# A change to a kernel

A Trainium2 kernel in Tile for eight cores. Each change is traced through the code before it is run; then its result is given, and at the end why.

## The reference

~~~python
import jax, jax.numpy as jnp
from jax import lax
import numpy as np
D_MODEL = 1024
BATCH = 1
SEQ = 2048
DEPTH = 1
CHUNK = 64
N_META = 16
META_PAD = CHUNK - N_META
MIX_WIDTH = D_MODEL
SWA_WIDTH = MIX_WIDTH // 2
GLA_WIDTH = MIX_WIDTH - SWA_WIDTH
SWA_HEAD_DIM = 64
SWA_Q_HEADS = SWA_WIDTH // SWA_HEAD_DIM
SWA_KV_HEADS = 2
SWA_GROUP = SWA_Q_HEADS // SWA_KV_HEADS
WINDOW = 128
WINDOW_CHUNKS = WINDOW // CHUNK
GLA_HEADS = 4
GLA_V_DIM = GLA_WIDTH // GLA_HEADS
GLA_K_DIM = GLA_V_DIM // 2
GLA_GATE_RANK = 16
GLA_GATE_NORMALIZER = 16.0
D_FF = -(-8 * D_MODEL // (3 * 256)) * 256
RMS_EPS = 1e-6
NEG_INF = -1e30
IN_SPLITS = (
    SWA_Q_HEADS * SWA_HEAD_DIM,
    SWA_KV_HEADS * SWA_HEAD_DIM,
    SWA_KV_HEADS * SWA_HEAD_DIM,
    GLA_HEADS * GLA_K_DIM,
    GLA_HEADS * GLA_K_DIM,
    GLA_HEADS * GLA_V_DIM,
    GLA_WIDTH,
    GLA_GATE_RANK,
)
IN_WIDTH = sum(IN_SPLITS)
kernel_name = "hymba_gla_swa_sink_hybrid"
def rms_norm(x, w):
    xf = x.astype(jnp.float32)
    y = xf * lax.rsqrt(jnp.mean(xf * xf, axis=-1, keepdims=True) + RMS_EPS)
    return (y * w.astype(jnp.float32)).astype(x.dtype)
def swa_sink_attention(q, k, v, sinks, valid):
    B, L = q.shape[0], q.shape[1]
    nc = L // CHUNK
    qb = q.reshape(B, nc, CHUNK, SWA_KV_HEADS, SWA_GROUP, SWA_HEAD_DIM)
    kb = k.reshape(B, nc, CHUNK, SWA_KV_HEADS, SWA_HEAD_DIM)
    vb = v.reshape(B, nc, CHUNK, SWA_KV_HEADS, SWA_HEAD_DIM)
    vmask = valid.reshape(nc, CHUNK)
    cidx = jnp.arange(nc)
    keys = [jnp.broadcast_to(kb[:, :1], kb.shape)]
    vals = [jnp.broadcast_to(vb[:, :1], vb.shape)]
    masks = [(cidx >= WINDOW_CHUNKS)[:, None] & vmask[0][None, :]]
    for off in range(WINDOW_CHUNKS - 1, -1, -1):
        pad = ((0, 0), (off, 0), (0, 0), (0, 0), (0, 0))
        keys.append(jnp.pad(kb, pad)[:, :nc])
        vals.append(jnp.pad(vb, pad)[:, :nc])
        masks.append(jnp.pad(vmask, ((off, 0), (0, 0)))[:nc] & (cidx >= off)[:, None])
    keys = jnp.concatenate(keys, axis=2)
    vals = jnp.concatenate(vals, axis=2)
    mask = jnp.concatenate(masks, axis=1)
    scale = SWA_HEAD_DIM ** -0.5
    s = jnp.einsum('bnqhgd,bnkhd->bnhgqk', qb, keys).astype(jnp.float32) * scale
    s = jnp.where(mask[None, :, None, None, None, :], s, NEG_INF)
    sink = sinks.astype(jnp.float32).reshape(SWA_KV_HEADS, SWA_GROUP)[None, None, :, :, None]
    m = jnp.maximum(jnp.max(s, axis=-1), sink)
    p = jnp.exp(s - m[..., None])
    denom = jnp.sum(p, axis=-1) + jnp.exp(sink - m)
    p = p / denom[..., None]
    o = jnp.einsum('bnhgqk,bnkhd->bnqhgd', p.astype(vals.dtype), vals)
    return o.reshape(B, L, SWA_Q_HEADS * SWA_HEAD_DIM)
def chunk_causal_gla(q, k, v, log_a, valid):
    B, L = q.shape[0], q.shape[1]
    nc = L // CHUNK
    vm = valid[None, :, None, None]
    k = jnp.where(vm, k.astype(jnp.float32), 0.0)
    log_a = jnp.where(vm, log_a, 0.0)
    qc = q.astype(jnp.float32).reshape(B, nc, CHUNK, GLA_HEADS, GLA_K_DIM) * (GLA_K_DIM ** -0.5)
    kc = k.reshape(B, nc, CHUNK, GLA_HEADS, GLA_K_DIM)
    vc = v.astype(jnp.float32).reshape(B, nc, CHUNK, GLA_HEADS, GLA_V_DIM)
    la = log_a.reshape(B, nc, CHUNK, GLA_HEADS, GLA_K_DIM)
    cum = jnp.cumsum(la, axis=2)
    total = cum[:, :, -1]
    kdec = kc * jnp.exp(total[:, :, None] - cum)
    U = jnp.einsum('bncht,bnchv->bnhtv', kdec, vc)
    G = jnp.exp(total)
    def step(S, inp):
        g, u = inp
        S = g[..., None] * S + u
        return S, S
    S0 = jnp.zeros((B, GLA_HEADS, GLA_K_DIM, GLA_V_DIM), jnp.float32)
    _, S_all = lax.scan(step, S0, (jnp.moveaxis(G, 1, 0), jnp.moveaxis(U, 1, 0)))
    S_all = jnp.moveaxis(S_all, 0, 1)
    o = jnp.einsum('bncht,bnhtv->bnchv', qc, S_all)
    return o.reshape(B, L, GLA_HEADS, GLA_V_DIM)
def setup_float32(seed: int = 0) -> dict:
    key = jax.random.key(0)
    ks = jax.random.split(key, 16)
    f32 = jnp.float32
    nrm = lambda k, shape, s: jax.random.normal(k, shape, f32) * s
    return {
        "x": nrm(ks[0], (BATCH, SEQ, D_MODEL), 1.0),
        "meta_tokens": nrm(ks[1], (N_META, D_MODEL), 1.0),
        "norm1_w": 1.0 + nrm(ks[2], (DEPTH, D_MODEL), 0.01),
        "w_in": nrm(ks[3], (DEPTH, D_MODEL, IN_WIDTH), D_MODEL ** -0.5),
        "gla_gate_w2": nrm(ks[4], (DEPTH, GLA_GATE_RANK, GLA_HEADS * GLA_K_DIM), GLA_GATE_RANK ** -0.5),
        "gla_gate_b": nrm(ks[5], (DEPTH, GLA_HEADS * GLA_K_DIM), 0.1),
        "gla_norm_w": 1.0 + nrm(ks[6], (DEPTH, GLA_V_DIM), 0.01),
        "swa_sinks": nrm(ks[7], (DEPTH, SWA_Q_HEADS), 0.5),
        "w_out": nrm(ks[8], (DEPTH, MIX_WIDTH, D_MODEL), MIX_WIDTH ** -0.5),
        "norm2_w": 1.0 + nrm(ks[9], (DEPTH, D_MODEL), 0.01),
        "w_gate": nrm(ks[10], (DEPTH, D_MODEL, D_FF), D_MODEL ** -0.5),
        "w_up": nrm(ks[11], (DEPTH, D_MODEL, D_FF), D_MODEL ** -0.5),
        "w_down": nrm(ks[12], (DEPTH, D_FF, D_MODEL), D_FF ** -0.5),
        "final_norm_w": 1.0 + nrm(ks[13], (D_MODEL,), 0.01),
    }
def reference_float32(x, meta_tokens, norm1_w, w_in, gla_gate_w2, gla_gate_b, gla_norm_w,
              swa_sinks, w_out, norm2_w, w_gate, w_up, w_down, final_norm_w):
    B = x.shape[0]
    meta = jnp.broadcast_to(meta_tokens[None].astype(x.dtype), (B, N_META, D_MODEL))
    h = jnp.concatenate([jnp.zeros((B, META_PAD, D_MODEL), x.dtype), meta, x], axis=1)
    L = h.shape[1]
    valid = jnp.arange(L) >= META_PAD
    bounds = np.cumsum(IN_SPLITS)[:-1].tolist()
    for l in range(DEPTH):
        hn = rms_norm(h, norm1_w[l])
        proj = hn @ w_in[l]
        sq, sk, sv, gq, gk, gv, gg, glr = jnp.split(proj, bounds, axis=-1)
        swa_out = swa_sink_attention(
            sq.reshape(B, L, SWA_Q_HEADS, SWA_HEAD_DIM),
            sk.reshape(B, L, SWA_KV_HEADS, SWA_HEAD_DIM),
            sv.reshape(B, L, SWA_KV_HEADS, SWA_HEAD_DIM),
            swa_sinks[l], valid)
        gate_logit = (glr @ gla_gate_w2[l] + gla_gate_b[l]).astype(jnp.float32)
        log_a = (jax.nn.log_sigmoid(gate_logit) / GLA_GATE_NORMALIZER).reshape(B, L, GLA_HEADS, GLA_K_DIM)
        gla_o = chunk_causal_gla(
            gq.reshape(B, L, GLA_HEADS, GLA_K_DIM),
            gk.reshape(B, L, GLA_HEADS, GLA_K_DIM),
            gv.reshape(B, L, GLA_HEADS, GLA_V_DIM),
            log_a, valid)
        gla_o = rms_norm(gla_o, gla_norm_w[l]).reshape(B, L, GLA_WIDTH).astype(hn.dtype)
        gla_out = gla_o * jax.nn.silu(gg)
        mix = jnp.concatenate([swa_out.astype(hn.dtype), gla_out], axis=-1) @ w_out[l]
        h = h + mix
        hn2 = rms_norm(h, norm2_w[l])
        h = h + (jax.nn.silu(hn2 @ w_gate[l]) * (hn2 @ w_up[l])) @ w_down[l]
    return rms_norm(h[:, META_PAD + N_META:], final_norm_w)
_drawn_inputs = setup_float32
def setup_float32(seed=0):
    import zlib
    import numpy as np
    out = dict(_drawn_inputs(seed))
    spreads = {}
    factors = {'norm1_w': 6.058,
     'gla_gate_b': 2.77,
     'gla_norm_w': 8.0,
     'swa_sinks': 8.0,
     'norm2_w': 8.0,
     'final_norm_w': 5.49}
    for name, (base, spread) in spreads.items():
        noise = np.random.default_rng([zlib.crc32(name.encode()), seed]).standard_normal(out[name].shape)
        drawn = base * np.exp(spread * noise) if base else spread * noise
        out[name] = __import__('jax').numpy.asarray(drawn.astype(out[name].dtype))
    for name, factor in factors.items():
        out[name] = (out[name] * factor).astype(out[name].dtype)
    return out
def setup_inputs():
    return {k: jnp.asarray(v).astype(jnp.bfloat16) for k, v in setup_float32(0).items()}
def reference(**inputs):
    out = reference_float32(**{k: v.astype(jnp.float32) for k, v in inputs.items()})
    return jax.tree.map(lambda v: v.astype(jnp.bfloat16), out)
~~~

## The kernel

This version passes the check below.

~~~python
import numpy as np
import ml_dtypes
import concourse.bass as bass
import concourse.tile as tile
from concourse import mybir
from concourse.libnrt import (
    PhysicalAddress,
    get_dma_mask_from_physical,
    logical_to_physical_core_id,
)
BF = mybir.dt.bfloat16
F32 = mybir.dt.float32
ACT = mybir.ActivationFunctionType
ALU = mybir.AluOpType
AX = mybir.AxisListType
ENG = mybir.EngineType
GROUPS = [list(range(8))]
EPS = 1e-6
NEG = -1e30
DFF = 2816
NFF = DFF // 128
NKV = 336
def input_shard_spec():
    return {}
def _tables():
    core = np.zeros((8, 88), np.float32)
    for r in range(8):
        core[r, 0] = NEG if r == 0 else 0.0
        for j in range(9):
            src = -1 if j == 8 else j
            core[r, 1 + j] = 1.0 if src < r else 0.0
            for i in range(8):
                core[r, 16 + 8 * j + i] = 1.0 if src < i < r else 0.0
    c = np.zeros((128, 400), np.float32)
    c[:, 0:128] = np.eye(128)
    a = np.arange(128)
    c[:, 128:256] = ((a[:, None] > a[None, :]) & (a[:, None] // 64 == a[None, :] // 64)) / 16.0
    c[:, 256:384] = 1.0
    for tt in range(2):
        for n in range(4):
            ch = 2 * tt + a // 64
            c[:, 384 + 8 * tt + n] = (ch == n) / 16.0
            c[:, 384 + 8 * tt + 4 + n] = (ch <= n) / 16.0
    return core, c.astype(ml_dtypes.bfloat16)
def kernel(tc, ins, outs):
    nc = tc.nc
    out = outs[0]
    x = ins["x"]
    w_in = ins["w_in"]
    core_np, const_np = _tables()
    core_d = nc.inline_tensor(core_np, name="core_tab")
    const_d = nc.inline_tensor(const_np, name="const_tab")
    from contextlib import ExitStack
    es = ExitStack()
    with es:
        cp = es.enter_context(tc.tile_pool(name="cp", bufs=1))
        wp = es.enter_context(tc.tile_pool(name="wp", bufs=1))
        wr = es.enter_context(tc.tile_pool(name="wr", bufs=6))
        sp = es.enter_context(tc.tile_pool(name="sp", bufs=2))
        pm = es.enter_context(tc.tile_pool(name="pm", bufs=4, space=bass.MemoryType.PSUM))
        pa = es.enter_context(tc.tile_pool(name="pa", bufs=2, space=bass.MemoryType.PSUM))
        pt = es.enter_context(tc.tile_pool(name="pt", bufs=2, space=bass.MemoryType.PSUM))
        p1 = tc.tile_pool(name="p1", bufs=1)
        ph1 = p1.__enter__()
        def mm_bank(shape, dt=F32):
            return pm.tile(shape, dt, name="mmb", tag="mmb")
        pid = nc.sync.partition_id()
        x0 = cp.tile([128, 2, 1024], BF, name="x0")
        x2 = ph1.tile([80, 1024], BF, name="x2")
        const = cp.tile([128, 400], BF, name="const")
        core = cp.tile([128, 88], F32, name="core")
        wrow = ph1.tile([1, 128], BF, name="wrow")
        n1 = ph1.tile([128, 1024], BF, name="n1")
        n2 = cp.tile([128, 1024], BF, name="n2")
        nf = cp.tile([128, 1024], BF, name="nf")
        for tt in range(2):
            nc.sync.dma_start(out=x0[:, tt, :], in_=x[0, bass.ds(pid * 256 + tt * 128, 128), :])
        nc.sync.dma_start(out=x2[16:80, :], in_=x[0, bass.ds((pid * 256 + 1984) % 2048, 64), :])
        nc.scalar.dma_start(out=n1[:], in_=ins["norm1_w"][0, :].partition_broadcast(128))
        nc.scalar.dma_start(out=const[:], in_=const_d[:, :])
        nc.scalar.dma_start(out=wrow[:], in_=ins["gla_norm_w"][:, :])
        nc.scalar.dma_start(out=x2[0:16, :], in_=ins["meta_tokens"][:, :])
        wi = w_in[0].rearrange("(k p) c -> p k c", p=128)
        wC = wp.tile([128, 8, 768], BF, name="wC", offset=0)
        wR = wp.tile([128, 8, 16], BF, name="wR", offset=12288)
        wA = wp.tile([128, 8, 768], BF, name="wA", offset=12544)
        wG = wp.tile([128, 8, 512], BF, name="wG", offset=24832)
        wQ = wp.tile([128, 8, 256], BF, name="wQ", offset=33024)
        for k0 in range(0, 8, 4):
            nc.sync.dma_start(out=wC[:, k0 : k0 + 4, :], in_=wi[:, k0 : k0 + 4, 0:768])
        nc.sync.dma_start(out=wR[:], in_=wi[:, :, 2304:2320])
        sk_bf = ph1.tile([128, 4], BF, name="sk_bf")
        sview = ins["swa_sinks"].rearrange("o (g r h) -> r o g h", g=2, r=2)
        for r_ in range(2):
            nc.gpsimd.dma_start(
                out=sk_bf[64 * r_ : 64 * r_ + 64, :].rearrange("p (g h) -> p g h", g=2),
                in_=sview[r_].to_broadcast([64, 2, 2]),
            )
        w2a = ph1.tile([17, 256], BF, name="w2a")
        nc.gpsimd.dma_start(out=w2a[0:16, :], in_=ins["gla_gate_w2"][0])
        nc.gpsimd.dma_start(out=w2a[16:17, :], in_=ins["gla_gate_b"][:, :])
        for k0 in range(0, 8, 4):
            nc.sync.dma_start(out=wA[:, k0 : k0 + 4, :], in_=wi[:, k0 : k0 + 4, 1024:1792])
        nc.sync.dma_start(out=core[:], in_=core_d[bass.ds(pid, 1), :].to_broadcast([128, 88]))
        wM = ph1.tile([128, 8, 192], BF, name="wM")
        w2m = ph1.tile([17, 128], BF, name="w2m")
        mp = pid // 4
        nc.sync.dma_start(out=wM[:, :, 0:128], in_=wi[:, :, bass.ds(mp * 128 + 1024, 128)])
        for h in range(2):
            nc.sync.dma_start(
                out=wM[:, :, 128 + 32 * h : 160 + 32 * h],
                in_=wi[:, :, bass.ds(mp * 256 + (pid % 4) * 32 + (1280 + 128 * h), 32)],
            )
        nc.sync.dma_start(out=w2m[0:16, :], in_=ins["gla_gate_w2"][0][:, bass.ds(mp * 128, 128)])
        nc.sync.dma_start(out=w2m[16:17, :], in_=ins["gla_gate_b"][:, bass.ds(mp * 128, 128)])
        nc.sync.dma_start(out=wG[:], in_=wi[:, :, 1792:2304])
        nc.sync.dma_start(out=wQ[:], in_=wi[:, :, 768:1024])
        nc.sync.dma_start(out=n2[:], in_=ins["norm2_w"][0, :].partition_broadcast(128))
        nc.sync.dma_start(out=nf[:], in_=ins["final_norm_w"][:].partition_broadcast(128))
        ident = const[:, 0:128]
        mstr = const[:, 128:256]
        ones = const[:, 256:384]
        epst = cp.tile([128, 1], F32, name="epst")
        nc.vector.memset(epst[:], EPS)
        nc.scalar.preload_act_table_set("natural_log_exp_and_others")
        wz = ph1.tile([128, 512], BF, name="wz")
        nc.vector.memset(wz[:], 0.0)
        wps0 = mm_bank([128, 512])
        def keep_warm(n):
            for _ in range(n):
                nc.tensor.matmul(wps0[:], wz[:, 0:128], wz[:], start=True, stop=True)
        warmup = tc.manual_schedule(engines={ENG.PE})
        warmup.__enter__()
        keep_warm(22)
        mhalf = cp.tile([128, 1], F32, name="mhalf")
        nc.vector.memset(mhalf[:], -0.5)
        hnT = ph1.tile([128, 8, NKV], BF, name="hnT")
        def rstd_of(cols, np_):
            v = sp.tile([128, 1], F32, name="fv", tag="fv", bufs=4)
            if len(cols) == 1:
                nc.vector.tensor_scalar(v[:np_], cols[0], EPS, None, ALU.add)
            else:
                nc.vector.scalar_tensor_tensor(v[:np_], cols[0], EPS, cols[1], ALU.add, ALU.add)
                for c in cols[2:]:
                    nc.vector.tensor_tensor(v[:np_], v[:np_], c, ALU.add)
            r = sp.tile([128, 1], F32, name="rstd", tag="rstd", bufs=4)
            nc.gpsimd.tensor_tensor(r[:np_], v[:np_], mhalf[:np_], ALU.pow)
            return r
        def meansq(src, np_, eng):
            ss = sp.tile([128, 1], F32, name="ss", tag="ss", bufs=4)
            junk = sp.tile([128, 1024], BF, name="junk", tag="junk")
            if eng == "act":
                nc.scalar.activation(junk[:np_], src, ACT.Square, scale=1.0 / 32, accum_out=ss[:np_])
            else:
                nc.vector.scalar_tensor_tensor(
                    junk[:np_], src, 1.0 / 1024, src, ALU.mult, ALU.mult, accum_out=ss[:np_]
                )
            return ss
        def norm_transpose(dst, src, r, w, np_, both, fill=0):
            xn = sp.tile([128, 1024], BF, name="xn", tag="xn")
            for h in range(2):
                cs = slice(512 * h, 512 * h + 512)
                nc.vector.scalar_tensor_tensor(xn[:np_, cs], src[:, cs], r[:np_], w[:np_, cs], ALU.mult, ALU.mult)
                ps = pt.tile([128, 8, 128], BF, name="trp", tag="trp")
                for k in range(4):
                    nc.tensor.transpose(
                        ps[:, k, :np_], xn[:np_, 512 * h + 128 * k : 512 * h + 128 * k + 128], ident[:np_, :np_]
                    )
                keep_warm(fill)
                if h and both:
                    nc.vector.tensor_copy(dst[:, 4:8, :], ps[:, 0:4, :np_])
                else:
                    nc.scalar.copy(dst[:, 4 * h : 4 * h + 4, :], ps[:, 0:4, :np_])
        for t in range(3):
            src, np_, c0 = (x0[:, t, :], 128, 80 + 128 * t) if t < 2 else (x2[:], 80, 0)
            ss = meansq(src, np_, "act")
            r = rstd_of([ss[:np_]], np_)
            norm_transpose(hnT[:, :, c0 : c0 + np_], src, r, n1, np_, t == 2, 1)
        warmup.__exit__(None, None, None)
        glrT = ph1.tile([17, NKV], BF, name="glrT")
        tc.keep_in_program_order(nc.gpsimd.memset(glrT[:], 1.0))
        kz = []
        for tt in range(2):
            t = ph1.tile([128, 2, 2, 2, 128], BF, name=f"kz{tt}")
            nc.vector.memset(t[:], 0.0)
            kz.append(t)
        kzm = ph1.tile([16, 2, 128], BF, name="kzm")
        nc.vector.memset(kzm[:], 0.0)
        kT = ph1.tile([128, 2, 2, NKV], BF, name="kT")
        nc.vector.memset(kT[:], 0.0)
        vwin = ph1.tile([128, 4, 2, 2, 128], BF, name="vwin")
        tc.keep_in_program_order(nc.gpsimd.memset(vwin[:], 0.0))
        vmeta = ph1.tile([128, 2, 128], BF, name="vmeta")
        tc.keep_in_program_order(nc.gpsimd.memset(vmeta[:], 0.0))
        gqz = ph1.tile([128, 2, 2, 256], BF, name="gqz")
        tc.keep_in_program_order(nc.gpsimd.memset(gqz[:], 0.0))
        gqd = ph1.tile([128, 2, 2, 256], BF, name="gqd")
        tc.keep_in_program_order(nc.gpsimd.memset(gqd[:], 0.0))
        pbuf = []
        for i in range(4):
            t = ph1.tile([128, 320], BF, name=f"pbuf{i}")
            tc.keep_in_program_order(nc.gpsimd.memset(t[:, 145:160], 0.0))
            pbuf.append(t)
        wcol = cp.tile([128, 1], F32, name="wcol")
        wps = pt.tile([128, 8, 128], BF, name="trp", tag="trp")
        nc.tensor.transpose(wps[:, 0, 0:1], wrow[:], ident[0:1, 0:1])
        nc.vector.tensor_copy(wcol[:], wps[:, 0, 0:1])
        gnf = wcol[:, 0:1]
        qT = ph1.tile([128, 4, 4, 64], BF, name="qT")
        la = ph1.tile([128, 3, 256], BF, name="la")
        esx = ph1.tile([128, 3, 256], F32, name="esx")
        lg = ph1.tile([128, 2, 8], F32, name="lg")
        dec = ph1.tile([128, 2, 8], F32, name="dec")
        snl = ph1.tile([128, 4], BF, name="snl")
        rcl = ph1.tile([128, 8, 4], BF, name="rcl")
        gv = ph1.tile([128, 2, 512], BF, name="gv")
        gvm = ph1.tile([16, 64], BF, name="gvm")
        snd = ph1.tile([128, 288], BF, name="snd")
        rcv = ph1.tile([128, 8, 288], BF, name="rcv")
        sloc = ph1.tile([128, 3, 2, 128], F32, name="sloc")
        slb = ph1.tile([128, 3, 2, 128], BF, name="slb")
        sg = ph1.tile([128, 4, 256], F32, name="sg")
        mixS = cp.tile([128, 4, 256], BF, name="mixS")
        mixG = cp.tile([128, 4, 256], BF, name="mixG")
        sinb = ph1.tile([128, 2, 128], BF, name="sinb")
        dg = ph1.tile([128, 2, 8, 128], BF, name="dg")
        STATES = (0, 1, 2, 3, 4, 5, 6, 8)
        U = [(n, g) for n in range(4) for g in range(2)]
        wo = wp.tile([128, 8, 1024], BF, name="wo", offset=45056)
        GB = 2
        NB = NFF // GB
        wg_t, wu_t, wd_t = [], [], []
        def load_wo():
            nc.vector.tensor_copy(wo[0:1, 0, 0:1], snl[0:1, 0:1])
            wov = ins["w_out"][0]
            for i in range(2):
                nc.sync.dma_start(
                    out=wo[:, 4 * i : 4 * i + 4, :], in_=wov[512 * i : 512 * i + 512, :].rearrange("(i p) c -> p i c", p=128)
                )
        def load_ffn():
            gv_ = ins["w_gate"][0].rearrange("(k p) c -> p k c", p=128)
            uv_ = ins["w_up"][0].rearrange("(k p) c -> p k c", p=128)
            for b in range(NB):
                for nm, lst, src in (("wg", wg_t, gv_), ("wu", wu_t, uv_)):
                    t = wr.tile([128, 8, GB * 128], BF, name=f"{nm}{b}", tag=nm)
                    if b == 0:
                        nc.vector.tensor_copy(t[0:1, 0, 0:1], snd[0:1, 0:1])
                    nc.sync.dma_start(out=t[:], in_=src[:, :, b * GB * 128 : (b + 1) * GB * 128])
                    lst.append(t)
            dv_ = ins["w_down"][0].rearrange("(k p) c -> p k c", p=128)
            for b in range(NB):
                t = wp.tile([128, GB, 1024], BF, name=f"wd{b}", offset=4096 * b)
                nc.sync.dma_start(out=t[:], in_=dv_[:, b * GB : (b + 1) * GB, :])
                wd_t.append(t)
        def proj_q(i):
            b = mm_bank([128, 512])
            for k in range(8):
                nc.tensor.matmul(b[:, 0:256], wC[:, k, 128 * i : 128 * i + 128], hnT[:, k, 80:336], start=k == 0, stop=k == 7)
            nc.scalar.mul(qT[:, :, i, :], b[:, 0:256].rearrange("p (n q) -> p n q", n=4), 0.125)
        def proj_k():
            b = mm_bank([128, 512])
            for k in range(8):
                nc.tensor.matmul(b[:, 0:NKV], wC[:, k, 512:640], hnT[:, k, :], start=k == 0, stop=k == 7)
            for g in range(2):
                o = 1 - g
                nc.vector.tensor_copy(kT[64 * g : 64 * g + 64, g, g, :], b[64 * g : 64 * g + 64, 0:NKV])
                nc.scalar.copy(kT[64 * o : 64 * o + 64, g, o, :], b[64 * g : 64 * g + 64, 0:NKV])
        st = {}
        def proj_glr():
            gp = pt.tile([128, 512], F32, name="trp", tag="trp")
            st["gp"] = gp
            for k in range(8):
                nc.tensor.matmul(gp[0:16, 0:NKV], wR[:, k, :], hnT[:, k, :], start=k == 0, stop=k == 7)
            nc.vector.tensor_copy(glrT[0:16, :], gp[0:16, 0:NKV])
        def scores(u):
            n, g = u
            s = pa.tile([128, 512], F32, name="scb", tag="scb")
            sv_ = s[:, 0:320].rearrange("p (h c) -> p h c", h=2)
            nc.vector.tensor_copy(sv_[:, :, 144], sk_bf[:, 2 * g : 2 * g + 2])
            lq = qT[:, n, 2 * g : 2 * g + 2, :].rearrange("p i q -> p (i q)")
            win = slice(16 + 64 * n, 144 + 64 * n)
            nc.tensor.matmul(s[:, 0:128], lq, kT[:, g, 0, win], start=True, stop=True)
            nc.tensor.matmul(s[:, 128:144], lq, kT[:, g, 0, 0:16], start=True, stop=True)
            nc.tensor.matmul(s[:, 160:176], lq, kT[:, g, 1, 0:16], start=True, stop=True)
            nc.tensor.matmul(s[:, 176:304], lq, kT[:, g, 1, win], start=True, stop=True)
            st[u] = s
        def row_max(u):
            n, g = u
            s = st[u]
            if n == 0:
                hal = s[:, 0:352].rearrange("p (h c) -> p h c", h=2)[:, :, 0:64]
                nc.vector.tensor_scalar(hal, hal, core[:, 0:1], None, ALU.add)
            nm = sp.tile([128, 2], F32, name="nm", tag="nm", bufs=3)
            sv_ = s[:, 0:320].rearrange("p (h c) -> p h c", h=2)
            nc.vector.tensor_reduce(nm[:], sv_[:, :, 0:145], AX.X, ALU.max, negate=True)
            st[u] = (s, nm)
        def exps(u):
            n, g = u
            s, nm = st[u]
            p = pbuf[(2 * n + g) % 4]
            den = sp.tile([128, 2], F32, name="den", tag="den", bufs=3)
            for hf in range(2):
                cs = slice(160 * hf, 160 * hf + 145)
                nc.scalar.activation(p[:, cs], s[:, cs], ACT.Exp, bias=nm[:, hf : hf + 1], accum_out=den[:, hf : hf + 1])
            st[u] = (p, den)
        def normalise(u):
            p, den = st[u]
            rd = sp.tile([128, 2], F32, name="rd", tag="rd", bufs=3)
            nc.vector.reciprocal(rd[:], den[:])
            for hf in range(2):
                cs = slice(160 * hf, 160 * hf + 145)
                nc.vector.tensor_scalar(p[:, cs], p[:, cs], rd[:, hf : hf + 1], None, ALU.mult)
        def transp(u):
            p, _ = st[u]
            pp = pt.tile([128, 8, 128], BF, name="trp", tag="trp")
            for m, c0 in enumerate((0, 176, 128)):
                nc.tensor.transpose(pp[:, m, :], p[:, c0 : c0 + 128], ident)
            pT = ph1.tile([128, 3, 128], BF, name="pT", tag="pT", bufs=8)
            if u[1] == 0:
                nc.vector.tensor_copy(pT[:], pp[:, 0:3, :])
            else:
                nc.scalar.copy(pT[:], pp[:, 0:3, :])
            st[u] = pT
        kvp = {}
        def kv_mm(t, k0):
            c0 = 80 + 128 * t
            if k0 == 0:
                kvp[t] = (mm_bank([128, 512]), mm_bank([128, 512]))
            kp, vp = kvp[t]
            for k in range(k0, k0 + 4):
                nc.tensor.matmul(kp[:, 0:256], hnT[:, k, c0 : c0 + 128], wA[:, k, 0:256], start=k == 0, stop=k == 7)
                nc.tensor.matmul(vp[:], hnT[:, k, c0 : c0 + 128], wA[:, k, 256:768], start=k == 0, stop=k == 7)
        def kv_out_v(t):
            nc.scalar.copy(gv[:, t, :], kvp[t][1][:])
        def kv_out_k(t):
            kv = kvp[t][0][:, 0:256].rearrange("p (r h d) -> p r h d", r=2, h=2)
            ev = esx[:, t, :].rearrange("p (r h d) -> p r h d", r=2, h=2)
            for par in range(2):
                for h in range(2):
                    hs = slice(64 * par, 64 * par + 64)
                    nc.vector.tensor_tensor(
                        kz[t][hs, par, h, :, 64 * h : 64 * h + 64], kv[hs, :, h, :], ev[hs, :, h, :], ALU.mult
                    )
        def state(n, meta=False):
            tt, par = n // 2, n % 2
            u = mm_bank([128, 2, 256])
            if meta:
                for h in range(2):
                    nc.tensor.matmul(u[:, 0, 128:160], kzm[:, h, :], gvm[:, 32 * h : 32 * h + 32], start=h == 0, stop=h == 1)
                nc.scalar.copy(snd[:, 256:288], u[:, 0, 128:160])
            for pr in range(2):
                for h in range(2):
                    nc.tensor.matmul(
                        u[:, pr, 0:128], kz[tt][:, par, h, pr, :], gv[:, tt, 256 * pr + 128 * h : 256 * pr + 128 * h + 128],
                        start=h == 0, stop=h == 1,
                    )
            if n == 0:
                nc.vector.tensor_copy(sloc[:, 0], u[:, :, 0:128])
                return
            for pr in range(2):
                dst = sloc[:, n, pr, :] if n < 3 else snd[:, 128 * pr : 128 * pr + 128]
                nc.vector.scalar_tensor_tensor(
                    dst, sloc[:, n - 1, pr, :], dec[:, pr, n : n + 1], u[:, pr, 0:128], ALU.mult, ALU.add
                )
        def proj_gq(pr):
            b = mm_bank([128, 512])
            for k in range(8):
                nc.tensor.matmul(
                    b[:, 0:256], wQ[:, k, 128 * pr : 128 * pr + 128], hnT[:, k, 80:336], start=k == 0, stop=k == 7
                )
            for h in range(2):
                hs = slice(64 * h, 64 * h + 64)
                nc.scalar.mul(gqz[hs, pr, h, :], b[hs, 0:256], 0.125)
        def gq_decay():
            for pr in range(2):
                for h in range(2):
                    hs = slice(64 * h, 64 * h + 64)
                    nc.gpsimd.tensor_tensor(
                        gqd[hs, pr, h, :].rearrange("p (n q) -> p n q", n=4),
                        gqz[hs, pr, h, :].rearrange("p (n q) -> p n q", n=4),
                        dec[hs, pr, 4:8].unsqueeze(2).to_broadcast([64, 4, 64]), ALU.mult,
                    )
        ggb = {}
        def proj_gg(hh):
            b = mm_bank([128, 2, 256])
            ggb[hh] = b
            for j in range(2):
                h = 2 * hh + j
                for k in range(8):
                    nc.tensor.matmul(
                        b[:, j, :], wG[:, k, 128 * h : 128 * h + 128], hnT[:, k, 80:336], start=k == 0, stop=k == 7
                    )
            e = sg[:, 2 * hh : 2 * hh + 2, :]
            nc.vector.tensor_scalar(e, b[:], -40.0, None, ALU.max)
            nc.scalar.activation(e, e, ACT.Exp, scale=-1.0)
            nc.scalar.activation(e, e, ACT.Ln, bias=1.0)
            nc.scalar.activation(e, e, ACT.Exp, scale=-1.0)
        def silu_out(hh):
            e = sg[:, 2 * hh : 2 * hh + 2, :]
            nc.vector.scalar_tensor_tensor(e, e, gnf, ggb[hh][:], ALU.mult, ALU.mult)
        def proj_v(n):
            c0, np_ = (16 + 64 * n, 128) if n < 4 else (0, 16)
            b = mm_bank([128, 512])
            for k in range(8):
                nc.tensor.matmul(b[:np_, 0:128], hnT[:, k, c0 : c0 + np_], wC[:, k, 640:768], start=k == 0, stop=k == 7)
            for h in range(2):
                src = b[:np_, 0:128].rearrange("p (g d) -> p g d", g=2)
                dst = vwin[:, n, :, h, 64 * h : 64 * h + 64] if n < 4 else vmeta[32 * h : 32 * h + 16, :, 64 * h : 64 * h + 64]
                if h == 0:
                    nc.scalar.copy(dst, src)
                else:
                    nc.vector.tensor_copy(dst, src)
        def values(n):
            ov = mm_bank([128, 512])
            for g in range(2):
                pT = st[n, g]
                og = ov[:, 128 * g : 128 * g + 128]
                nc.tensor.matmul(og, vwin[:, n, g, 0, :], pT[:, 0, :], start=True, stop=False)
                nc.tensor.matmul(og, vwin[:, n, g, 1, :], pT[:, 1, :], start=False, stop=False)
                nc.tensor.matmul(og, vmeta[:, g, :], pT[:, 2, :], start=False, stop=True)
            nc.scalar.copy(mixS[:, :, 64 * n : 64 * n + 64], ov[:, 0:256].rearrange("p (i q) -> p i q", i=4))
        gla = {}
        def gla_out(pr):
            ob = pa.tile([128, 2, 256], F32, name="scb", tag="scb")
            for n in range(4):
                qs = slice(64 * n, 64 * n + 64)
                own = slb[:, n, pr, :] if n < 3 else snd[:, 128 * pr : 128 * pr + 128]
                nc.tensor.matmul(ob[:, :, qs], own, gqz[:, pr, :, qs], start=True, stop=False)
                nc.tensor.matmul(ob[:, :, qs], sinb[:, pr, :], gqd[:, pr, :, qs], start=False, stop=True)
            osq = ph1.tile([128, 2, 256], BF, name="osq", tag="osq", bufs=2)
            nc.scalar.activation(osq[:], ob[:], ACT.Square)
            gla[pr] = (ob, osq)
        def gla_norm(pr):
            ob, osq = gla[pr]
            sb = pt.tile([128, 2, 256], F32, name="trp", tag="trp")
            nc.tensor.matmul(sb[:], ones, osq[:], start=True, stop=True)
            rr = ph1.tile([128, 2, 256], F32, name="rr", tag="rr", bufs=2)
            nc.scalar.activation(rr[:], sb[:], ACT.Ln, bias=epst[:], scale=1.0 / 128)
            nc.scalar.activation(rr[:], rr[:], ACT.Exp, scale=-0.5)
            nc.vector.tensor_tensor(rr[:], rr[:], sg[:, 2 * pr : 2 * pr + 2, :], ALU.mult)
            nc.vector.tensor_tensor(mixG[:, 2 * pr : 2 * pr + 2, :], rr[:], ob[:], ALU.mult)
        def collect(dst, src, name):
            with tc.collective(replica_groups=GROUPS, shared_outs=[dst[:]], sems=1, stream=name) as cc:
                (rs,) = cc.sems
                inc = cc.remote_dma_broadcast_einops(dst[:], src[:], remote_sem=rs, repeat="R p f -> S p R f")
                cc.wait_inc(rs, inc, acquire=[dst[:]])
        def soft_scores(n):
            scores((n, 0))
            scores((n, 1))
        def soft_max(n):
            for g in range(2):
                row_max((n, g))
                exps((n, g))
        region = tc.manual_schedule(engines={ENG.PE, ENG.Activation, ENG.DVE})
        region.__enter__()
        for i in range(4):
            proj_q(i)
        proj_k()
        proj_glr()
        kv_mm(0, 0)
        gp, kp0 = st["gp"], kvp[0][0]
        zb = pt.tile([128, 2, 256], F32, name="trp", tag="trp")
        for tt in range(2):
            nc.tensor.matmul(zb[:, tt, :], glrT[:, 80 + 128 * tt : 208 + 128 * tt], w2a[:], start=True, stop=True)
        nc.tensor.matmul(gp[0:16, 336:464], glrT[:, 0:16], w2m[:], start=True, stop=True)
        zv, zm = zb[:].rearrange("p a b -> p (a b)"), gp[0:16, 336:464]
        lsa = ph1.tile([128, 512], F32, name="lsa")
        lsm = ph1.tile([16, 128], F32, name="lsm")
        def log_parts(a, z):
            nc.scalar.activation(a[:], z, ACT.Abs)
            nc.scalar.activation(a[:], a[:], ACT.Exp, scale=-1.0)
            nc.scalar.activation(a[:], a[:], ACT.Ln, bias=1.0)
        log_parts(lsa, zv)
        soft_scores(0)
        soft_max(0)
        nc.vector.scalar_tensor_tensor(la[:, 0:2, :].rearrange("p a b -> p (a b)"), zv, 0.0, lsa[:], ALU.min, ALU.subtract)
        kv_mm(0, 4)
        for k in range(8):
            nc.tensor.matmul(kp0[0:16, 256:448], hnT[:, k, 0:16], wM[:, k, :], start=k == 0, stop=k == 7)
        log_parts(lsm, zm)
        normalise((0, 0))
        sfx = pt.tile([128, 2, 256], F32, name="trp", tag="trp")
        for tt in range(2):
            nc.tensor.matmul(sfx[:, tt, :], mstr, la[:, tt, :], start=True, stop=True)
        nc.scalar.activation(esx[:, 0:2, :], sfx[:], ACT.Exp)
        for pr in range(2):
            for tt in range(2):
                nc.tensor.matmul(
                    kp0[:, 448 + 8 * pr : 456 + 8 * pr], la[:, tt, 128 * pr : 128 * pr + 128],
                    const[:, 384 + 8 * tt : 392 + 8 * tt], start=tt == 0, stop=tt == 1,
                )
        normalise((0, 1))
        nc.vector.scalar_tensor_tensor(la[0:16, 2, 0:128], zm, 0.0, lsm[:], ALU.min, ALU.subtract)
        kv_mm(1, 0)
        nc.vector.tensor_copy(lg[:], kp0[:, 448:464].rearrange("p (a b) -> p a b", a=2))
        nc.vector.tensor_copy(snl[:, 0:2], lg[:, :, 7])
        nc.vector.tensor_tensor(snl[:, 2:4], lg[:, :, 7], snl[:, 0:2], ALU.subtract)
        collect(rcl, snl, "lg")
        kv_out_v(0)
        nc.scalar.copy(gvm[:], kp0[0:16, 384:448])
        soft_scores(1)
        load_wo()
        nc.tensor.matmul(gp[0:16, 0:128], mstr[0:16, 0:16], la[0:16, 2, 0:128], start=True, stop=True)
        nc.scalar.activation(esx[0:16, 2, 0:128], gp[0:16, 0:128], ACT.Exp)
        nc.scalar.activation(dec[:], lg[:], ACT.Exp)
        kv_out_k(0)
        for g in range(2):
            transp((0, g))
        for h in range(2):
            hs = slice(64 * h, 64 * h + 64)
            nc.vector.tensor_tensor(kzm[:, h, hs], kp0[0:16, 256 + 64 * h : 320 + 64 * h], esx[0:16, 2, hs], ALU.mult)
        soft_max(1)
        kv_mm(1, 4)
        kv_out_v(1)
        state(0, meta=True)
        normalise((1, 0))
        kv_out_k(1)
        state(1)
        normalise((1, 1))
        proj_gq(0)
        state(2)
        state(3)
        for g in range(2):
            transp((1, g))
        soft_scores(2)
        collect(rcv, snd, "st")
        load_ffn()
        for n in range(3):
            nc.gpsimd.tensor_copy(slb[:, n], sloc[:, n])
        proj_gq(1)
        gq_decay()
        soft_max(2)
        proj_v(0)
        proj_v(1)
        rT = ph1.tile([128, 2, 8], F32, name="rT")
        rTv = rcl[:].rearrange("p r a -> p a r")
        nc.vector.tensor_tensor(rT[:], rTv[:, 0:2, :], rTv[:, 2:4, :], ALU.add)
        wt = ph1.tile([128, 2, 9, 8], F32, name="wt")
        for pr in range(2):
            nc.vector.tensor_tensor(
                wt[:, pr],
                rT[:, pr, :].unsqueeze(1).to_broadcast([128, 9, 8]),
                core[:, 16:88].rearrange("p (j i) -> p j i", j=9),
                ALU.mult,
            )
        wj = ph1.tile([128, 2, 9], F32, name="wj")
        nc.vector.tensor_reduce(wj[:], wt[:], AX.X, ALU.add)
        nc.scalar.activation(wj[:], wj[:], ACT.Exp)
        for g in range(2):
            normalise((2, g))
        nc.vector.tensor_tensor(wj[:], wj[:], core[:, 1:10].unsqueeze(1).to_broadcast([128, 2, 9]), ALU.mult)
        proj_v(2)
        for g in range(2):
            transp((2, g))
        soft_scores(3)
        proj_v(3)
        soft_max(3)
        proj_v(4)
        for i, j in enumerate(STATES):
            for pr in range(2):
                eng = nc.vector if (2 * i + pr) % 3 else nc.gpsimd
                eng.tensor_scalar(dg[:, pr, i, :], ident, wj[:, pr, j : j + 1], None, ALU.mult)
        for g in range(2):
            normalise((3, g))
        proj_gg(0)
        for g in range(2):
            transp((3, g))
        proj_gg(1)
        silu_out(0)
        cmb = pa.tile([128, 512], F32, name="scb", tag="scb")
        for pr in range(2):
            for i, j in enumerate(STATES):
                src = rcv[:, j, 128 * pr : 128 * pr + 128] if j < 8 else rcv[:, 4 * pr : 4 * pr + 4, 256:288]
                nc.tensor.matmul(cmb[:, 128 * pr : 128 * pr + 128], dg[:, pr, i, :], src, start=i == 0, stop=i == 7)
        nc.scalar.copy(sinb[:], cmb[:, 0:256].rearrange("p (a b) -> p a b", a=2))
        values(0)
        values(1)
        gla_out(0)
        silu_out(1)
        gla_out(1)
        values(2)
        gla_norm(0)
        values(3)
        gla_norm(1)
        region.__exit__(None, None, None)
        tc.keep_in_program_order(nc.scalar.preload_act_table(ACT.Silu))
        p1.__exit__(None, None, None)
        ph2 = es.enter_context(tc.tile_pool(name="p2", bufs=1, reuse_waits="tile"))
        h1 = ph2.tile([128, 2, 1024], F32, name="h1")
        h2T = ph2.tile([128, 8, 256], BF, name="h2T")
        ssq = ph2.tile([128, 2, 4], F32, name="ssq")
        def square_sum(src, col, w):
            junk = sp.tile([128, 1024], BF, name="junk", tag="junk")
            nc.scalar.activation(junk[:, :w], src, ACT.Square, scale=1.0 / 32, accum_out=col)
        for tt in range(2):
            for dh in range(2):
                b = mm_bank([128, 512])
                for kt in range(8):
                    src = mixS if kt < 4 else mixG
                    nc.tensor.matmul(
                        b[:], src[:, kt % 4, 128 * tt : 128 * tt + 128], wo[:, kt, 512 * dh : 512 * dh + 512],
                        start=kt == 0, stop=kt == 7,
                    )
                sl = slice(512 * dh, 512 * dh + 512)
                nc.vector.tensor_tensor(h1[:, tt, sl], b[:], x0[:, tt, sl], ALU.add)
                square_sum(h1[:, tt, sl], ssq[:, tt, dh : dh + 1], 512)
            r = rstd_of([ssq[:, tt, i : i + 1] for i in range(2)], 128)
            norm_transpose(h2T[:, :, 128 * tt : 128 * tt + 128], h1[:, tt, :], r, n2, 128, True)
        act = ph2.tile([128, NFF, 256], BF, name="act")
        def ffn_up(f, c0, w_):
            b = mm_bank([128, 2, 256])
            bi, bo = f // GB, (f % GB) * 128
            for w, lst in ((0, wg_t), (1, wu_t)):
                for k in range(8):
                    nc.tensor.matmul(
                        b[:, w, 0:w_], lst[bi][:, k, bo : bo + 128], h2T[:, k, c0 : c0 + w_], start=k == 0, stop=k == 7
                    )
            sl_ = ph2.tile([128, 256], F32, name="sil", tag="sil", bufs=2)
            nc.scalar.activation(sl_[:, 0:w_], b[:, 0, 0:w_], ACT.Silu)
            nc.vector.tensor_tensor(act[:, f, c0 : c0 + w_], sl_[:, 0:w_], b[:, 1, 0:w_], ALU.mult)
        NSPLIT = 4
        for f in range(NSPLIT):
            ffn_up(f, 0, 128)
        for f in range(NSPLIT):
            ffn_up(f, 128, 128)
        for f in range(NSPLIT, NFF):
            ffn_up(f, 0, 256)
        fin = ph2.tile([128, 2, 1024], BF, name="fin")
        recv = [
            wp.tile([128, 8, 1024], BF, name="recv0", offset=45056),
            ph2.tile([128, 8, 1024], BF, name="recv1"),
        ]
        ov = out[0].rearrange("(r t p) d -> t p r d", r=8, t=2)
        for tt in range(2):
            fs = ph2.tile([128, 4], F32, name=f"fs{tt}")
            hn = h1[:, tt, :]
            parts = ((0, 512), (512, 512)) if tt == 0 else ((0, 512), (512, 384), (896, 128))
            for i, (d0, w) in enumerate(parts):
                b = mm_bank([128, 512])
                for f in range(NFF):
                    nc.tensor.matmul(
                        b[:, 0:w], act[:, f, 128 * tt : 128 * tt + 128], wd_t[f // GB][:, f % GB, d0 : d0 + w],
                        start=f == 0, stop=f == NFF - 1,
                    )
                sl = slice(d0, d0 + w)
                nc.vector.tensor_tensor(hn[:, sl], b[:, 0:w], hn[:, sl], ALU.add)
                square_sum(hn[:, sl], fs[:, i : i + 1], w)
                nc.vector.tensor_tensor(hn[:, sl], hn[:, sl], nf[:, sl], ALU.mult)
            r = rstd_of([fs[:, i : i + 1] for i in range(len(parts))], 128)
            nc.vector.tensor_scalar(fin[:, tt, 0:640], hn[:, 0:640], r[:], None, ALU.mult)
            nc.scalar.mul(fin[:, tt, 640:1024], hn[:, 640:1024], r[:])
            PIECES = 1 if tt == 0 else 4
            rows = 128 // PIECES
            with tc.collective(replica_groups=GROUPS, shared_outs=[recv[tt][:]], sems=PIECES, stream=f"g{tt}") as cc:
                for arm in tc.SwitchCoreId([ENG.Pool, ENG.SP], n=128):
                    rank = arm.logical % 8
                    base = arm.logical - rank
                    root = logical_to_physical_core_id(base, arm.node_id_4)
                    pa = PhysicalAddress.from_phys(root, node_id=arm.node_id_4)
                    if rank:
                        for i in range(PIECES):
                            ps_ = slice(rows * i, rows * i + rows)
                            cc.remote_dma(
                                recv[tt][ps_, rank, :], fin[ps_, tt, :], remote_sem=cc.sems[i], pid=pa.pnc,
                                routing_id=pa.rid,
                                dma_engine_mask=get_dma_mask_from_physical(int(arm) % 128, root),
                            )
                    else:
                        cc.wait_entry_barrier(synchronizes=[])
                        tot = 0
                        for r_ in range(1, 8):
                            ph = logical_to_physical_core_id(base + r_, arm.node_id_4)
                            tot += bin(get_dma_mask_from_physical(ph, root)).count("1")
                        nc.sync.dma_start(out=ov[tt, :, 0, :], in_=fin[:, tt, :])
                        for i in range(PIECES):
                            ps_ = slice(rows * i, rows * i + rows)
                            cc.wait_inc(cc.sems[i], tot, acquire=[recv[tt][ps_]])
                            nc.sync.dma_start(out=ov[tt, ps_, 1:8, :], in_=recv[tt][ps_, 1:8, :])
~~~

## The check

Each version is built for the chip and then run in the instruction-level simulator with its race detector on. The run must end, and the outputs must be finite and agree with the reference within bounds. A version can fail by a data race, a semaphore race, a deadlock, NaN or inf, wrong values, a read of memory that it has not written, or a refusal by the build. The simulator fills memory that was never written with NaN and refuses most reads of bytes that still belong to an earlier tile. Tile gives a tile its slot at its first write; tiles of one tag take their slots in the order in which the code first writes them, while other ready work may be reordered; a deadlock over slots is found when the kernel is built.

## Change 1, to the kernel above

~~~diff
--- before.py
+++ after.py
@@ -188,7 +188,7 @@
         nc.vector.memset(kzm[:], 0.0)
         kT = ph1.tile([128, 2, 2, NKV], BF, name="kT")
         nc.vector.memset(kT[:], 0.0)
-        vwin = ph1.tile([128, 4, 2, 2, 128], BF, name="vwin")
+        vwin = ph1.tile([128, 4, 640], BF, name="vwin")
         tc.keep_in_program_order(nc.gpsimd.memset(vwin[:], 0.0))
         vmeta = ph1.tile([128, 2, 128], BF, name="vmeta")
         tc.keep_in_program_order(nc.gpsimd.memset(vmeta[:], 0.0))
@@ -230,21 +230,18 @@
         GB = 2
         NB = NFF // GB
         wg_t, wu_t, wd_t = [], [], []
-        def load_wo():
-            nc.vector.tensor_copy(wo[0:1, 0, 0:1], snl[0:1, 0:1])
+        def load_wo(i):
+            nc.vector.tensor_copy(wo[0:1, 4 * i, 0:1], (snd if i else snl)[0:1, 0:1])
             wov = ins["w_out"][0]
-            for i in range(2):
-                nc.sync.dma_start(
-                    out=wo[:, 4 * i : 4 * i + 4, :], in_=wov[512 * i : 512 * i + 512, :].rearrange("(i p) c -> p i c", p=128)
-                )
+            nc.sync.dma_start(
+                out=wo[:, 4 * i : 4 * i + 4, :], in_=wov[512 * i : 512 * i + 512, :].rearrange("(i p) c -> p i c", p=128)
+            )
         def load_ffn():
             gv_ = ins["w_gate"][0].rearrange("(k p) c -> p k c", p=128)
             uv_ = ins["w_up"][0].rearrange("(k p) c -> p k c", p=128)
             for b in range(NB):
                 for nm, lst, src in (("wg", wg_t, gv_), ("wu", wu_t, uv_)):
                     t = wr.tile([128, 8, GB * 128], BF, name=f"{nm}{b}", tag=nm)
-                    if b == 0:
-                        nc.vector.tensor_copy(t[0:1, 0, 0:1], snd[0:1, 0:1])
                     nc.sync.dma_start(out=t[:], in_=src[:, :, b * GB * 128 : (b + 1) * GB * 128])
                     lst.append(t)
             dv_ = ins["w_down"][0].rearrange("(k p) c -> p k c", p=128)
@@ -272,18 +269,21 @@
             for k in range(8):
                 nc.tensor.matmul(gp[0:16, 0:NKV], wR[:, k, :], hnT[:, k, :], start=k == 0, stop=k == 7)
             nc.vector.tensor_copy(glrT[0:16, :], gp[0:16, 0:NKV])
+        def sinks(n):
+            for g in range(2):
+                s = pa.tile([128, 512], F32, name="scb", tag="scb")
+                sv_ = s[:, 0:320].rearrange("p (h c) -> p h c", h=2)
+                nc.vector.tensor_copy(sv_[:, :, 144], sk_bf[:, 2 * g : 2 * g + 2])
+                st[n, g] = s
         def scores(u):
             n, g = u
-            s = pa.tile([128, 512], F32, name="scb", tag="scb")
-            sv_ = s[:, 0:320].rearrange("p (h c) -> p h c", h=2)
-            nc.vector.tensor_copy(sv_[:, :, 144], sk_bf[:, 2 * g : 2 * g + 2])
+            s = st[u]
             lq = qT[:, n, 2 * g : 2 * g + 2, :].rearrange("p i q -> p (i q)")
             win = slice(16 + 64 * n, 144 + 64 * n)
             nc.tensor.matmul(s[:, 0:128], lq, kT[:, g, 0, win], start=True, stop=True)
             nc.tensor.matmul(s[:, 128:144], lq, kT[:, g, 0, 0:16], start=True, stop=True)
             nc.tensor.matmul(s[:, 160:176], lq, kT[:, g, 1, 0:16], start=True, stop=True)
             nc.tensor.matmul(s[:, 176:304], lq, kT[:, g, 1, win], start=True, stop=True)
-            st[u] = s
         def row_max(u):
             n, g = u
             s = st[u]
@@ -344,16 +344,16 @@
         def state(n, meta=False):
             tt, par = n // 2, n % 2
             u = mm_bank([128, 2, 256])
-            if meta:
-                for h in range(2):
-                    nc.tensor.matmul(u[:, 0, 128:160], kzm[:, h, :], gvm[:, 32 * h : 32 * h + 32], start=h == 0, stop=h == 1)
-                nc.scalar.copy(snd[:, 256:288], u[:, 0, 128:160])
             for pr in range(2):
                 for h in range(2):
                     nc.tensor.matmul(
                         u[:, pr, 0:128], kz[tt][:, par, h, pr, :], gv[:, tt, 256 * pr + 128 * h : 256 * pr + 128 * h + 128],
                         start=h == 0, stop=h == 1,
                     )
+            if meta:
+                for h in range(2):
+                    nc.tensor.matmul(u[:, 0, 128:160], kzm[:, h, :], gvm[:, 32 * h : 32 * h + 32], start=h == 0, stop=h == 1)
+                nc.scalar.copy(snd[:, 256:288], u[:, 0, 128:160])
             if n == 0:
                 nc.vector.tensor_copy(sloc[:, 0], u[:, :, 0:128])
                 return
@@ -403,20 +403,21 @@
             b = mm_bank([128, 512])
             for k in range(8):
                 nc.tensor.matmul(b[:np_, 0:128], hnT[:, k, c0 : c0 + np_], wC[:, k, 640:768], start=k == 0, stop=k == 7)
-            for h in range(2):
-                src = b[:np_, 0:128].rearrange("p (g d) -> p g d", g=2)
-                dst = vwin[:, n, :, h, 64 * h : 64 * h + 64] if n < 4 else vmeta[32 * h : 32 * h + 16, :, 64 * h : 64 * h + 64]
-                if h == 0:
-                    nc.scalar.copy(dst, src)
-                else:
-                    nc.vector.tensor_copy(dst, src)
+            src = b[:np_, 0:128].rearrange("p (g d) -> p g d", g=2)
+            if n < 4:
+                dst = vwin[:, n, :].rearrange("p (h x) -> p h x", h=2)[:, :, 0:256]
+                dst = dst.rearrange("p h (g d) -> p h g d", g=2)[:, :, :, 0:64]
+                nc.scalar.copy(dst, src.unsqueeze(1).to_broadcast([128, 2, 2, 64]))
+            else:
+                nc.scalar.copy(vmeta[0:16, :, 0:64], src)
+                nc.vector.tensor_copy(vmeta[32:48, :, 64:128], src)
         def values(n):
             ov = mm_bank([128, 512])
             for g in range(2):
                 pT = st[n, g]
                 og = ov[:, 128 * g : 128 * g + 128]
-                nc.tensor.matmul(og, vwin[:, n, g, 0, :], pT[:, 0, :], start=True, stop=False)
-                nc.tensor.matmul(og, vwin[:, n, g, 1, :], pT[:, 1, :], start=False, stop=False)
+                nc.tensor.matmul(og, vwin[:, n, 128 * g : 128 * g + 128], pT[:, 0, :], start=True, stop=False)
+                nc.tensor.matmul(og, vwin[:, n, 256 + 128 * g : 384 + 128 * g], pT[:, 1, :], start=False, stop=False)
                 nc.tensor.matmul(og, vmeta[:, g, :], pT[:, 2, :], start=False, stop=True)
             nc.scalar.copy(mixS[:, :, 64 * n : 64 * n + 64], ov[:, 0:256].rearrange("p (i q) -> p i q", i=4))
         gla = {}
@@ -471,6 +472,7 @@
             nc.scalar.activation(a[:], a[:], ACT.Exp, scale=-1.0)
             nc.scalar.activation(a[:], a[:], ACT.Ln, bias=1.0)
         log_parts(lsa, zv)
+        sinks(0)
         soft_scores(0)
         soft_max(0)
         nc.vector.scalar_tensor_tensor(la[:, 0:2, :].rearrange("p a b -> p (a b)"), zv, 0.0, lsa[:], ALU.min, ALU.subtract)
@@ -498,8 +500,9 @@
         collect(rcl, snl, "lg")
         kv_out_v(0)
         nc.scalar.copy(gvm[:], kp0[0:16, 384:448])
+        sinks(1)
         soft_scores(1)
-        load_wo()
+        load_wo(0)
         nc.tensor.matmul(gp[0:16, 0:128], mstr[0:16, 0:16], la[0:16, 2, 0:128], start=True, stop=True)
         nc.scalar.activation(esx[0:16, 2, 0:128], gp[0:16, 0:128], ACT.Exp)
         nc.scalar.activation(dec[:], lg[:], ACT.Exp)
@@ -512,11 +515,12 @@
         soft_max(1)
         kv_mm(1, 4)
         kv_out_v(1)
-        state(0, meta=True)
         normalise((1, 0))
         kv_out_k(1)
+        normalise((1, 1))
+        sinks(2)
+        state(0, meta=True)
         state(1)
-        normalise((1, 1))
         proj_gq(0)
         state(2)
         state(3)
@@ -524,14 +528,10 @@
             transp((1, g))
         soft_scores(2)
         collect(rcv, snd, "st")
+        load_wo(1)
         load_ffn()
         for n in range(3):
             nc.gpsimd.tensor_copy(slb[:, n], sloc[:, n])
-        proj_gq(1)
-        gq_decay()
-        soft_max(2)
-        proj_v(0)
-        proj_v(1)
         rT = ph1.tile([128, 2, 8], F32, name="rT")
         rTv = rcl[:].rearrange("p r a -> p a r")
         nc.vector.tensor_tensor(rT[:], rTv[:, 0:2, :], rTv[:, 2:4, :], ALU.add)
@@ -546,42 +546,47 @@
         wj = ph1.tile([128, 2, 9], F32, name="wj")
         nc.vector.tensor_reduce(wj[:], wt[:], AX.X, ALU.add)
         nc.scalar.activation(wj[:], wj[:], ACT.Exp)
-        for g in range(2):
-            normalise((2, g))
+        proj_gq(1)
+        gq_decay()
+        soft_max(2)
         nc.vector.tensor_tensor(wj[:], wj[:], core[:, 1:10].unsqueeze(1).to_broadcast([128, 2, 9]), ALU.mult)
-        proj_v(2)
-        for g in range(2):
-            transp((2, g))
-        soft_scores(3)
-        proj_v(3)
-        soft_max(3)
-        proj_v(4)
         for i, j in enumerate(STATES):
             for pr in range(2):
                 eng = nc.vector if (2 * i + pr) % 3 else nc.gpsimd
                 eng.tensor_scalar(dg[:, pr, i, :], ident, wj[:, pr, j : j + 1], None, ALU.mult)
+        proj_v(0)
+        proj_v(1)
         for g in range(2):
-            normalise((3, g))
+            normalise((2, g))
+        sinks(3)
+        proj_v(2)
+        proj_v(3)
+        for g in range(2):
+            transp((2, g))
+        soft_scores(3)
         proj_gg(0)
-        for g in range(2):
-            transp((3, g))
-        proj_gg(1)
-        silu_out(0)
-        cmb = pa.tile([128, 512], F32, name="scb", tag="scb")
+        soft_max(3)
+        proj_v(4)
+        cmb = mm_bank([128, 512])
         for pr in range(2):
             for i, j in enumerate(STATES):
                 src = rcv[:, j, 128 * pr : 128 * pr + 128] if j < 8 else rcv[:, 4 * pr : 4 * pr + 4, 256:288]
                 nc.tensor.matmul(cmb[:, 128 * pr : 128 * pr + 128], dg[:, pr, i, :], src, start=i == 0, stop=i == 7)
         nc.scalar.copy(sinb[:], cmb[:, 0:256].rearrange("p (a b) -> p a b", a=2))
+        for g in range(2):
+            normalise((3, g))
+        silu_out(0)
+        proj_gg(1)
+        gla_out(0)
+        gla_out(1)
+        for g in range(2):
+            transp((3, g))
         values(0)
+        gla_norm(0)
         values(1)
-        gla_out(0)
-        silu_out(1)
-        gla_out(1)
         values(2)
-        gla_norm(0)
+        gla_norm(1)
         values(3)
-        gla_norm(1)
         region.__exit__(None, None, None)
         tc.keep_in_program_order(nc.scalar.preload_act_table(ACT.Silu))
         p1.__exit__(None, None, None)
~~~

### Trace

1. The diff, hunk by hunk.
 - `vwin` becomes `[128, 4, 640]`, with the same Pool memset.
 - `load_wo(i)` loads one half of `wo`, each gated by a DVE copy from `snl` or `snd`. `load_ffn` loses its two gating copies.
 - `sinks(n)` takes over the allocation of two `scb` tiles and the write of column 144. `scores` reads `st[u]`.
 - `state(0, meta=True)` runs its meta matmuls after the two pair groups.
 - `proj_v` writes `vwin` with one broadcast ACT copy, and `values` slices columns 128g and 256+128g.
 - The main sequence is reordered: `sinks` calls, `state(0)` later, the `rT/wt/wj` block before `proj_gq(1)`, `dg` earlier, `cmb` moved from `scb` to `mmb`, and the tail from `normalise((3, g))` to `gla_norm(1)` rearranged.

2. Does the new `vwin` layout put values where the matmul reads them? Splitting 640 by h=2 gives a stride of 320. `[:, :, 0:256]` is then split by g at 128, keeping 0:64. The writes are h=0: 0..63 and 128..191; h=1: 320..383 and 448..511.
 The reads for h=0 are 0..127 and 128..255, data in the low half and memset zeros in the high half. For h=1, `256 + 128 * g : 384 + 128 * g` gives 256..383 and 384..511, zeros first and data at local columns 64..127. This equals the old layout. The source `unsqueeze(1).to_broadcast([128, 2, 2, 64])` is a PSUM read with a zero step on ACT, and the output is bf16 in SBUF. The memset covers every gap. Sound.

3. `vmeta` keeps rows 0:16 and 32:48 with columns 0:64 and 64:128, the old destinations on the old engines.

4. Space: `vwin` grows from 4096 to 5120 bytes per partition. During ph1, with 32-byte padding: wp 45056+16384 = 61440; wr 2·6·4096 = 49152; cp about 13536; sp about 8864; ph1 about 78016, of which pT 6144, hnT 5376, vwin 5120, rcv 4608, and sg, rr, dg and kz 4096 each. The sum is about 211008. The Trainium skill's SBUF page gives about 208 KiB usable, about 212,800 bytes, so about 1,800 bytes remain. It fits by this count.

5. Do the early `sinks` calls deadlock on the two `scb` slots? `sinks(1)` needs `exps((0, *))`, issued by `soft_max(0)` earlier. `sinks(2)` follows `soft_max(1)`, `sinks(3)` follows `soft_max(2)`, and `gla_out(0)` and `gla_out(1)` follow `soft_max(3)`. Each slot is released by work earlier in the ordered DVE, ACT and PE streams, so no cycle arises. Column 144 (and 304) lies outside 0:128, 128:144, 160:176 and 176:304, so the matmuls leave the sink value intact.

6. Does moving the meta group spoil an accumulation in `u`? The pair groups at columns 0:128 and 256:384 finish first. The meta start at 128:160 then clears bits across the bank but no data (the Trainium skill's PSUM page says first_mm clears bits, not data). Its second matmul adds only to 128:160, whose bits the first set. The ACT copy and the DVE copy of the same bank belong to one tile, which Tile serialises. Closed.

7. `mmb` has four slots. `kp0`, `vp0`, `kp1`, `vp1` are live before `state(0)`. `kv_out_v(0)` has released `vp0`, and the `kzm` copies release `kp0`; both precede `state(0)`. At the tail: ggb[0], `proj_v(4)`, `cmb`, ggb[1], each with readers issued earlier or in its own call. `cmb` in `mmb` needs a slot freed by a `proj_v` copy. No cycle.

8. Gating copies: without them wg0 and wu0 DMAs may start earlier, into slots no one else holds. `wo[0:1, 4, 0:1]` is written by DVE and then overwritten by the second DMA, a tracked write-after-write. `snd` column 0 is written by `state(3)` first. Closed.

9. `rT` now waits on `rcl` in DVE before `soft_max(2)`. The `snl` send and all `snd` producers precede it, so no core waits on work behind that wait. `pbuf` reuse is safe: `exps((2, *))` follows `transp((0, *))`, and `exps((3, *))` follows `transp((1, *))`. The three `den` slots are freed by earlier `normalise` calls.

10. Tail: who finishes `sg` before `gla_norm`? `proj_gg(hh)` leaves `e = sg[:, 2 * hh : 2 * hh + 2, :]` as exp(-ln(1+exp(-gg))), the sigmoid alone. The factor `gnf` and the factor gg come only from `nc.vector.scalar_tensor_tensor(e, e, gnf, ggb[hh][:], ALU.mult, ALU.mult)` in `silu_out`.
 Counting calls: the diff removes `silu_out(0)` and `silu_out(1)`, and adds only `silu_out(0)` before `proj_gg(1)`. The resulting tail is `silu_out(0)`, `proj_gg(1)`, `gla_out(0)`, `gla_out(1)`, transposes, `values(0)`, `gla_norm(0)`, `values(1)`, `values(2)`, `gla_norm(1)`, `values(3)`.

11. Could another line supply it? `proj_gg` is unchanged, and `gla_norm(1)` multiplies `rr` by `sg[:, 2:4, :]` and by `ob`, nothing more. So GLA heads 2 and 3 carry normalised o times sigmoid(gg), without gg and without the norm weight, which is about 8. All bytes are written and finite, so neither NaN nor an unwritten read results. ggb[1] is simply released after its clamp read.

12. Size: `mixG[:, 2:4]` is 256 of the 1024 inputs to `w_out`. The correct entries are of order 8·silu(gg), several units with either sign; the faulty ones are of order 0.5 times a unit variable. With weights of std 1/32, the change in `mix` is of order one or more, against x of std 1, and it passes through the FFN and final norm into every row.

13. Forecast: slots, layout, accumulation and space close. The certain fault on every schedule is the missing `silu_out(1)`, which leaves half of the GLA heads ungated by gg and unscaled. The run is expected to end with finite outputs that disagree with the reference.

Verdict before the run: it gives wrong values (chance of passing: 2 in 100).

### Result

The version gave wrong values.

~~~text
AssertionError: relative error 9.154910e-01 > 2e-2
assert 0.9154909716557992 < 0.02
~~~

## Trying a fix

Steps 10 and 11 found this fault: `silu_out(1)` is gone, so `gla_norm(1)` uses an unscaled sigmoid. The message's relative error 0.9154909716557992, against its bound 0.02, is that loss carried through `w_out`. The repair restores the call beside `gla_out(0)`, ahead of `gla_norm(1)`.

~~~diff
--- before.py
+++ after.py
@@ -579,4 +579,5 @@
         proj_gg(1)
         gla_out(0)
+        silu_out(1)
         gla_out(1)
         for g in range(2):
~~~

`proj_gg(1)` and the `wcol` copy precede the restored call, and `gla_norm(1)` follows it, so heads 2 and 3 regain gg and the weight. No tile is added. The bank of `ggb[1]` is held until this DVE read, which comes before the copies of `transp((3, g))` and the `values` calls, so no slot cycle forms. The remaining risk is a second numeric slip hidden by the large error, but layouts, sinks and the meta group check out. Chance of passing: 93 in 100.

The patched version passed the check.

The pass confirms that the missing call was the whole numeric fault in this check; no chip ran the patched version. The patch cures it, since `sg[:, 2:4, :]` again gets both factors; it also makes DVE issue this call before the `transp((3, 0))` copy, and holds the bank of `ggb[1]` until this DVE read. Any place after `proj_gg(1)` and before `gla_norm(1)` gives the same values. All else of the change is kept.

## Why change 1 failed

The rule is the reference's own code: `gla_o * jax.nn.silu(gg)` after `rms_norm(gla_o, gla_norm_w[l])`, for every head. Before the change, one `silu_out` call for each half, ahead of its `gla_norm`, kept it. A chip executing the failing version's instructions would also compute heads 2 and 3 with the sigmoid alone, without gg and the norm weight, so its output would be wrong too (not run).

The trace in hindsight. The forecast was right. Steps 10 and 11 decided it, by counting the `silu_out` calls and showing that nothing else supplies gg or `gnf`.

Step 12 has one false size: "of order 8·silu(gg), several units". `norm1_w` is scaled by 6.058 and `w_in` has std 1/32 over 1024 inputs, so gg has std about 6. Then silu(gg) has rms near 4.3, and the product is about 34. The direction of the argument stands.

The byte total in step 4 recounts to 211008. The patched version keeps the wider `vwin`, the `sinks` calls, the meta order, `cmb` in `mmb` and `load_ffn` without its gating copies. The doubts in steps 2 to 9 are therefore settled for this check; no chip run shows them.

To carry over. When a change reshuffles a long sequence of per-half calls, count each call before and after, and check that every in-place finishing step, such as the one that turns a sigmoid into a gated value, still runs once for each half before its reader.
